# A change to a kernel

A Trainium2 kernel in raw Bass. Each change is traced through the code before it is run; then its result is given, and at the end why.

## The inputs

From the reference program:

~~~python
D_MODEL = 1024
BATCH = 1
SEQ = 256
DEPTH = 1
HEAD_DIM = 64
N_HEADS_DSA = 8
N_HEADS_MOBA = 8
N_IDX_HEADS = 4
IDX_DIM = 64
DSA_TOPK = 256
MOBA_BLOCK = 256
MOBA_TOPK = 3
N_BUCKETS = 32
MAX_DISTANCE = 128
D_FF = 2816
Q_BLOCK = 128
MOBA_Q_CHUNK = 32
EPS = 1e-6
W_DSA = N_HEADS_DSA * HEAD_DIM
W_MOBA = N_HEADS_MOBA * HEAD_DIM
W_IDX_Q = N_IDX_HEADS * IDX_DIM
SPLIT_SIZES = (W_DSA, W_DSA, W_DSA, W_MOBA, W_MOBA, W_MOBA, W_IDX_Q, IDX_DIM, N_IDX_HEADS, 2 * D_MODEL)
SPLIT_POINTS = tuple(int(v) for v in np.cumsum(SPLIT_SIZES)[:-1])
D_IN = int(sum(SPLIT_SIZES))
N_HEADS = 8
V_DIM = 2 * HEAD_DIM
QK_WIDTH = N_HEADS * 2 * HEAD_DIM
ATTN_WIDTH = N_HEADS * V_DIM
LRU_WIDTH = D_MODEL
LRU_BLOCKS = 8
LRU_BLOCK = LRU_WIDTH // LRU_BLOCKS
CONV_WIDTH = 4
LRU_C = 8.0
D_FF_2 = 4 * D_MODEL
IN_WIDTH = 3 * QK_WIDTH // 2 * 0 + QK_WIDTH + QK_WIDTH + ATTN_WIDTH + 2 * LRU_WIDTH + 2 * D_MODEL
_drawn_inputs = setup_inputs
def setup_inputs(seed=0):
    out = dict(first_inputs(seed))
    for name, value in second_inputs(seed + 1).items():
        if name != "x":
            out[name + "_2"] = value
    return out
def setup_inputs(seed=0):
    import zlib
    import numpy as np
    out = dict(_drawn_inputs(seed))
    spreads = {}
    factors = {'ffn1_norm': 3.417,
     'mix_norm': 3.237,
     'b_gate': 4.936,
     'q_norm_dsa': 8.0,
     'k_norm_dsa': 8.0,
     'q_norm_moba': 8.0,
     'k_norm_moba': 8.0,
     'ffn2_norm': 6.012,
     'rel_bias': 3.342,
     'q_norm_g_2': 9.947,
     'k_norm_g_2': 10.338,
     'lambda_q1_2': 8.0,
     'lambda_k1_2': 7.015,
     'lambda_q2_2': 200.0,
     'subln_g_2': 26.92,
     'b_rg_a_2': 200.0,
     'b_rg_x_2': 200.0,
     'lambda_k2_2': 64.0,
     'conv_w_2': 32.592,
     'conv_b_2': 64.0,
     'w_rg_a_2': 64.0,
     'w_rg_x_2': 64.0,
     'lru_lambda_2': 64.0,
     'w_proj_rnn_2': 29.904,
     'norm_mlp_g_2': 8.0,
     'rel_bias_2': 2.867}
    for name, (base, spread) in spreads.items():
        noise = np.random.default_rng([zlib.crc32(name.encode()), seed]).standard_normal(out[name].shape)
        drawn = base * np.exp(spread * noise) if base else spread * noise
        out[name] = __import__('jax').numpy.asarray(drawn.astype(out[name].dtype))
    for name, factor in factors.items():
        out[name] = (out[name] * factor).astype(out[name].dtype)
    return out
~~~

## The kernel

This version passes the check below. Parts that the changes do not touch are left out, as marked.

~~~python
import math
from contextlib import ExitStack
import numpy as np
import concourse.bass as bass
from concourse import mybir
F32 = mybir.dt.float32
F32R = mybir.dt.float32r
U16 = mybir.dt.uint16
ACT = mybir.ActivationFunctionType
ALU = mybir.AluOpType
AX = mybir.AxisListType
P = 128
SEQ = 256
# ... lines 14 to 16 left out
W = 512
# ... lines 18 to 21 left out
NH = 8
# ... lines 23 to 27 left out
GU = 256
# ... lines 29 to 31 left out
SPAN = 3 * P
# ... lines 33 to 96 left out
LOADED = [n for n, kind in enumerate(KINDS) if kind not in OPERAND]
PAIR_AT = [(stage, i) for stage, pairs in enumerate(FIRST_PAIRS + (PAIRS,)) for i in pairs]
# ... lines 99 to 121 left out
M1_STEP = [21 + k for k in range(2 * NH)]
M1_LOGITS = {p: [k for k, q in enumerate(M1_STEP) if max(q - (k == 1), 0) == p] for p in range(M1_STEP[-1] + 1)}
# ... lines 124 to 137 left out
def at(seq, p):
    return seq.index(p) if p in seq else -1
def blocks(seq, p):
    return range(4 * seq.index(p), 4 * seq.index(p) + 4)
def half_of(seq, p):
    return slice(4 * seq.index(p), 4 * seq.index(p) + 4)
# ... lines 144 to 220 left out
def program(nc, a, out):
    ctx = ExitStack()
    with ctx:
# ... lines 224 to 242 left out
        sums = small[:, 56:88]
        inv = small[:, 88:120]
# ... lines 245 to 275 left out
        with scope() as s:
            bias_m = sb("bias_m", [P, NH, SEQ], F32, s)
            bias_a = sb("bias_a", [P, NH, SPAN], F32, s)
# ... lines 279 to 285 left out
            l1 = sb("l1", [P, 4, SPAN], F32, s)
            pt1 = sb("pt1", [P, 4, SPAN], F32, s)
# ... lines 288 to 295 left out
            with scope() as s2:
                idx = sb("idx", [P, NT, 448], F32, s2)
                idxt = sb("idxt", [P, 3, SEQ], F32, s2)
                score = sb("score", [P, SPAN], F32, s2)
                relus = sb("relus", [P, SPAN], F32, s2)
# ... lines 301 to 303 left out
        with scope() as s:
# ... lines 305 to 311 left out
            with scope() as s2:
# ... lines 313 to 316 left out
                l2 = sb("l2", [P, 2, 3, SPAN], F32, s2)
                pt2 = sb("pt2", [P, 2, SPAN], F32, s2)
# ... lines 319 to 365 left out
        S = bank[2:4]
# ... lines 367 to 407 left out
        dve_step = sem("dve_step")
# ... lines 409 to 427 left out
        h_p = sem("h_p")
        m_n = sem("m_n")
# ... lines 430 to 498 left out
        def _(sp_eng):
# ... lines 500 to 681 left out
            def quarter(k):
                t, h = BY_COLUMNS[k]
                cut = slice(h * W, (h + 1) * W)
                sp_eng.dma_start(resid[:, t, cut], x_view[:, t, cut]).then_inc(x_in[k], 16)
# ... lines 686 to 709 left out
            for j, name in enumerate(("conv_w_2", "conv_b_2", "b_rg_a_2", "b_rg_x_2", "lru_lambda_2")):
# ... lines 711 to 717 left out
            for j, name in enumerate(("mix_norm", "ffn2_norm", "norm_mix_g_2", "norm_mlp_g_2")):
# ... lines 719 to 721 left out
            for j, name in enumerate(("q_norm_dsa", "k_norm_dsa", "q_norm_moba", "k_norm_moba",
# ... lines 723 to 733 left out
            for c, (first, width, _) in enumerate(IN1):
# ... lines 735 to 745 left out
                if c == 3:
                    sp_eng.dma_start(bias_a[:, :, 0:SEQ], skewed(0, SEQ)).then_inc(bias_a_in, 16)
                    sp_eng.dma_start(bias_a[:, :, SEQ:SPAN], skewed(0, P)).then_inc(bias_a_in, 16)
# ... lines 749 to 777 left out
            for c, (first, _) in enumerate(IN2):
# ... lines 779 to 791 left out
                if c == 4:
                    for j, name in enumerate(("w_rg_a_2", "w_rg_x_2")):
# ... lines 794 to 832 left out
            for k, (t, first, width) in enumerate(((0, 0, W), (0, W, W), (1, 0, W), (1, W, W // 2),
# ... lines 834 to 839 left out
        def _(pool):
            steps = [0]
            def step(ins):
                steps[0] += 1
                ins.then_inc(pool_step, 1)
                pool.wait_ge(pool_step, steps[0])
            step(nc.gpsimd.memset(ident[:, :], 0.0))
            step(nc.gpsimd.affine_select(out=ident[:, :], in_=ident[:, :], compare_op=ALU.not_equal, fill=1.0,
# ... lines 848 to 855 left out
            def head_rstd(var_sem, rstd_sem, m, first):
                pool.wait_ge(var_sem, m + 1)
                s = slice(8 * (first + m), 8 * (first + m) + 8)
# ... lines 859 to 865 left out
            view = score[:, P:SPAN].rearrange("p (b j) -> p b j", b=2)
# ... lines 867 to 884 left out
            for b in range(8):
                pool.wait_ge(k_trev, 6 if b < 4 else 8)
                for tap in range(TAPS):
# ... lines 888 to 892 left out
                    else:
                        step(nc.gpsimd.tensor_scalar(rg[:, b, :], src, w, 0.0, ALU.mult, ALU.add))
                        ins = nc.gpsimd.tensor_tensor(xc[:, b, :], xc[:, b, :], rg[:, b, :], ALU.add)
                        if tap < TAPS - 1:
                            step(ins)
# ... lines 898 to 914 left out
        def _(act):
            done_by_act = {}
            def step(ins, signal=None):
                signal = act_step if signal is None else signal
                done_by_act[signal] = done_by_act.get(signal, 0) + 1
                ins.then_inc(signal, 1)
                act.wait_ge(signal, done_by_act[signal])
# ... lines 922 to 938 left out
            def split_hi_part(n, part):
# ... lines 940 to 943 left out
                cut = slice(2 * part, 2 * part + 2)
                ins = nc.scalar.activation(hi[s][:, cut, :], raw[r % RING][:, cut, :], ACT.Copy)
# ... lines 946 to 952 left out
            def turned_hi(r, k, dst, gains=None):
                t, b = ROUNDS[r][k]
                act.wait_ge(n_xt, 4 * r + k + 1)
                for j in range(4):
                    if gains is None and j > 0:
                        break
                    kt = slice(4 * b, 4 * b + 4) if gains is None else slice(4 * b + j, 4 * b + j + 1)
# ... lines 960 to 984 left out
            def sum_hi(stage, m):
                act.wait_ge(pairs.s_made, 5 * stage + (3, 5, 4, 6)[m - 1] - 1)
                cut = slice(4 * (m - 1), 4 * m)
                nc.scalar.activation(sums_h[stage][:, cut, :], x_block[m], ACT.Copy).then_inc(pairs.s_hi, 1)
# ... lines 989 to 1016 left out
            def ffn_planes(f, i, t):
# ... lines 1018 to 1020 left out
                cut = slice(i % 2 * GU, i % 2 * GU + GU)
                nc.scalar.activation(halves[:, t, :].rearrange("p (s c) -> p s c", s=2),
                                     hid[:, t, cut].bitcast(U16).rearrange("p (c s) -> p s c", s=2),
# ... lines 1024 to 1241 left out
            def plain_planes(i, t):
# ... lines 1243 to 1245 left out
                step(nc.scalar.activation(hid[:, t, :], (G, X)[i % 2][t][:, :], ACT.Relu, scale=rstd_x[:, t:t + 1]),
                     last.acted)
                step(nc.scalar.activation(hid[:, t, :], hid[:, t, :], ACT.Square))
# ... lines 1249 to 1251 left out
            def square(j, k):
                c = (c11, c21, c22, c12)[k]
                rstd = rstd_x[:, 0:1] if k in (0, 3) else rstd_x[:, 1:2]
                if k == 1:
                    act.wait_ge(used, pair_unit(j, "p4") + 1)
                    step(nc.scalar.activation(c, G[0][:, :], ACT.Relu, scale=rstd), last.acted)
                else:
                    act.wait_ge(pairs.added, 3 * j + (1, 0, 2, 3)[k])
                    step(nc.scalar.activation(c, c, ACT.Relu, scale=rstd))
                step(nc.scalar.activation(c, c, ACT.Square))
# ... lines 1262 to 1339 left out
            def half_squares(k):
                t, h = BY_COLUMNS[k]
                act.wait_ge(x_in[k], 16)
                cut = slice(h * W, (h + 1) * W)
                ins = nc.scalar.activation(xn[:, t, cut], resid[:, t, cut], ACT.Square,
                                           accum_out=(ss_left if h == 0 else ss_x)[:, t:t + 1])
                ins.then_inc(n_left if h == 0 else n_sq, 1)
            def second_hi(part):
# ... lines 1348 to 1352 left out
                cut = slice(2 * part, 2 * part + 2)
                ins = nc.scalar.activation(hi[2][:, cut, :], raw[2][:, cut, :], ACT.Copy)
# ... lines 1355 to 1380 left out
            for p in range(4 * len(IN1)):
# ... lines 1382 to 1390 left out
                if key is not None:
# ... lines 1392 to 1395 left out
                    if kk == "idx":
                        nc.scalar.activation(idxt[:, :, tt * P:(tt + 1) * P],
                                             X[0][:, 0:SPAN].rearrange("p (k c) -> p k c", c=P),
# ... lines 1399 to 1419 left out
                if M1_DOTS <= p < M1_DOTS + NIDX:
# ... lines 1421 to 1424 left out
                    nc.scalar.activation(relus[:, :], S[h % 2][:, 0:SPAN], ACT.Relu,
                                         scale=HD ** -0.5 * NIDX ** -0.5).then_inc(m_relu, 1)
                k = at(M1_STEP, p - 3)
                if k >= 0:
# ... lines 1429 to 1431 left out
                    nc.scalar.activation(pt1[:, k % 4, :], PT[:, 0:SPAN], ACT.Copy).then_inc(m_ptc, 1)
                if u == 1 and kind != "g":
# ... lines 1434 to 1439 left out
                    if kind == "idx":
                        step(nc.scalar.activation(idx[:, t, 0:320], G[t][:, 0:320], ACT.Copy, scale=rstd))
                        step(nc.scalar.activation(idx[:, t, 320:384], G[t][:, 256:320], ACT.Copy, scale=rstd))
# ... lines 1443 to 1460 left out
                k = at(M1_STEP, p - 1)
                if k >= 0:
                    act.wait_ge(h_l, k + 1)
                    for q, s in enumerate((slice(0, SEQ), slice(SEQ, SPAN))):
                        e = nc.scalar.activation(l1[:, k % 4, s], l1[:, k % 4, s], ACT.Exp,
                                                 bias=nmax[:, 2 * k + q:2 * k + q + 1],
                                                 accum_out=sums[:, 2 * k + q:2 * k + q + 1])
                    e.then_inc(h_p, 1)
                j = at(M1_OUT, p)
# ... lines 1470 to 1497 left out
            for p in range(4 * len(IN2)):
# ... lines 1499 to 1502 left out
                if p == 0:
                    for j, name in enumerate(("lambda_q1_2", "lambda_k1_2", "lambda_q2_2", "lambda_k2_2")):
# ... lines 1505 to 1512 left out
                if p == 8:
                    act.wait_ge(k_lamsum, 1)
                    nc.scalar.activation(lam[:, 2:4], lam[:, 0:2], ACT.Exp).then_inc(k_lamexp, 1)
                    step(nc.scalar.activation(sp[:, 0, :], cols[:, C_LAM:C_LAM + 8], ACT.Abs))
                    nc.scalar.activation(sp[:, 1, :], sp[:, 0, :], ACT.Exp, scale=-1.0).then_inc(k_spexp, 1)
                key = key_at(M2_T, p)
                if key is not None and key[0] in (1, 4):
# ... lines 1520 to 1524 left out
                    rows = slice(tt * P, (tt + 1) * P)
                    nc.scalar.activation(k_2[:, 4 * (cc // 3):4 * (cc // 3) + 4, rows], view, ACT.Copy,
                                         scale=cols[:, C_GAIN + 5:C_GAIN + 6]).then_inc(k_trev, 1)
                for h in range(NH):
                    if M2_STEP[2 * h + 1] + 4 == p:
# ... lines 1530 to 1532 left out
                        nc.scalar.activation(pt2[:, h % 2, :], PT[:, 0:SPAN], ACT.Copy).then_inc(k_ptc, 1)
                    if M2_STEP[2 * h + 1] + 5 == p:
                        act.wait_ge(k_pv, h + 1)
                        for tt, o in ((1, O[h % 2][:, P:SEQ]), (0, O[h % 2][:, 0:P])):
                            ins = nc.scalar.activation(xn[:, tt, h * P:(h + 1) * P], o, ACT.Copy,
                                                       scale=inv[:, 4 * h + 1 - tt:4 * h + 2 - tt])
# ... lines 1539 to 1567 left out
                k = at(M2_STEP, p - 1)
                if k >= 0:
                    h, half = k // 2, k % 2
                    act.wait_ge(h_l, 2 * NH + k + 1)
                    for q, s in enumerate((slice(0, SEQ), slice(SEQ, SPAN))):
                        e = nc.scalar.activation(l2[:, half, h % 3, s], l2[:, half, h % 3, s], ACT.Exp,
                                                 bias=nmax[:, 2 * k + q:2 * k + q + 1],
                                                 accum_out=sums[:, 2 * k + q:2 * k + q + 1])
                    e.then_inc(h_p, 1)
# ... lines 1577 to 1584 left out
                m = at(M2_OUT_T, p)
# ... lines 1586 to 1590 left out
                if M2_RI <= p < M2_RI + 8:
                    b = p - M2_RI
                    act.wait_ge(k_ri, b + 1)
                    step(nc.scalar.activation(rg[:, b, :], S[b % 2][:, 0:SEQ], ACT.Sigmoid,
# ... lines 1595 to 1620 left out
            def recurrence_hi(half):
                act.wait_ge(k_rnn, 4 * half + 4)
                act.wait_ge(used, U_P2)
                b = slice(4 * half, 4 * half + 4)
# ... lines 1625 to 1643 left out
        def _(dve):
            steps = [0]
            def step(ins):
                steps[0] += 1
                ins.then_inc(dve_step, 1)
                dve.wait_ge(dve_step, steps[0])
# ... lines 1650 to 1660 left out
            def split_lo_part(n, part, width=W, by_halves=False):
# ... lines 1662 to 1666 left out
                cut = slice(2 * part, 2 * part + 2)
                ins = nc.vector.tensor_tensor(lo[s][:, cut, 0:width], raw[slot(n) % RING][:, cut, 0:width],
                                              hi[s][:, cut, 0:width].bitcast(F32), ALU.subtract)
# ... lines 1670 to 1675 left out
            def turned_lo(r, k, dst_hi, dst, gains=None):
                t, b = ROUNDS[r][k]
                rows = slice(t * P, (t + 1) * P)
                dve.wait_ge(n_xh, 4 * r + k + 1)
                if gains is None:
                    kt = slice(4 * b, 4 * b + 4)
# ... lines 1682 to 1715 left out
            def x_sums(f, first, past):
# ... lines 1717 to 1719 left out
                for count, (dst, left, right, op) in enumerate((
# ... lines 1721 to 1731 left out
            def sum_lo(stage, m):
                dve.wait_ge(pairs.s_hi, 4 * stage + (1, 3, 2, 4)[m - 1])
                cut = slice(4 * (m - 1), 4 * m)
                nc.vector.tensor_tensor(sums_l[stage][:, cut, :], x_block[m], sums_h[stage][:, cut, :].bitcast(F32),
# ... lines 1736 to 1742 left out
            def ffn_hidden(f, i, t):
# ... lines 1744 to 1747 left out
                cut = slice(i % 2 * GU, i % 2 * GU + GU)
                nc.vector.scalar_tensor_tensor(hid[:, t, cut], src[:, GU:2 * GU], rstd_x[:, t:t + 1],
# ... lines 1750 to 2061 left out
            def logits(bank_, dst, bias, k, done):
                for q, (s, b) in enumerate(((slice(0, SEQ), bias[0]), (slice(SEQ, SPAN), bias[1]))):
# ... lines 2064 to 2069 left out
            def gated(q, t, gates, y0, ev, units, per):
# ... lines 2071 to 2079 left out
                else:
                    g = gates[:, t, c * W:(c + 1) * W]
                    step(nc.vector.tensor_tensor(g, src[:, :], g, ALU.mult))
# ... lines 2083 to 2097 left out
                split_lo(base + 2)
                variance(j, 0)
                norm_lo(j, 3)
                variance(j, 1)
            dve.wait_ge(gain0_tr, 1)
            nc.vector.tensor_copy(gain0[:, :], bank[2][:, 0:KT]).then_inc(gain0_done, 1)
            def slot_lo(n, j):
                if j < 3:
                    dve.wait_ge(first_hi, 3 * n + j + 1)
                else:
                    dve.wait_ge(hi_done, n + 1)
                ins = nc.vector.tensor_tensor(lo[n][:, j, :], raw[n][:, j, :], hi[n][:, j, :].bitcast(F32),
                                              ALU.subtract)
                ins.then_inc(first_lo if j < 3 else lo_done, 1)
            def first_turned_lo(k, j):
                t, b = BY_COLUMNS[k]
                if k == 0 and j < 3:
                    dve.wait_ge(first_xh, 1 + j)
                else:
                    dve.wait_ge(n_xh, k + 1)
                kt, rows = 4 * b + j, slice(t * P, (t + 1) * P)
                ins = nc.vector.scalar_tensor_tensor(xl[:, kt, rows], first_bank(k, j)[:, j * P:(j + 1) * P],
                                                     gain0[:, kt:kt + 1], xh[:, kt, rows].bitcast(F32),
                                                     ALU.mult, ALU.subtract)
                ins.then_inc(first_xl if j < 3 else n_xl, 1)
            def first_variance(t):
                dve.wait_ge(n_sq, t + 1)
                nc.vector.scalar_tensor_tensor(var_x[:, t:t + 1], ss_x[:, t:t + 1], 1.0 / D, var_left[:, t:t + 1],
                                               ALU.mult, ALU.add).then_inc(n_var, 1)
            def second_lo(part):
                if part == 0:
                    dve.wait_ge(first_hi, 7)
                else:
                    dve.wait_ge(hi_done, 3)
                cut = slice(2 * part, 2 * part + 2)
                ins = nc.vector.tensor_tensor(lo[2][:, cut, :], raw[2][:, cut, :], hi[2][:, cut, :].bitcast(F32),
                                              ALU.subtract)
                ins.then_inc(first_lo if part == 0 else lo_done, 1)
            first_turned_lo(0, 0)
            slot_lo(0, 0)
            for j in range(1, 4):
                first_turned_lo(0, j)
            for j in range(1, 4):
                slot_lo(0, j)
            for j in range(4):
                first_turned_lo(1, j)
            slot_lo(1, 0)
            for j in range(4):
                first_turned_lo(2, j)
            for j in range(1, 4):
                slot_lo(1, j)
            dve.wait_ge(n_left, 2)
            step(nc.vector.tensor_scalar(var_left, ss_left, 1.0 / D, EPS, ALU.mult, ALU.add))
            for j in range(4):
                first_turned_lo(3, j)
            second_lo(0)
            first_variance(0)
            def constants():
                dve.wait_ge(f_mm, 1)
                step(nc.vector.tensor_copy(cols[:, :], DB[1][0][:, 0:C_ROWS]))
                nc.vector.tensor_copy(ftab[:, 0:SEQ], DB[1][0][0:24, C_ROWS:C_ROWS + SEQ]).then_inc(ftab_done, 1)
                for g, scale in ((C_GAIN, HD ** -0.5), (C_GAIN + 2, HD ** -0.5), (C_GAIN + 4, HD ** -0.5),
                                 (C_SUB, 1.0 - LAMBDA_INIT)):
                    nc.vector.tensor_scalar(cols[:, g:g + 1], cols[:, g:g + 1], scale, None,
                                            ALU.mult).then_inc(cols_done, 1)
                dve.wait_ge(cols_done, 4)
                g = C_GAIN + 2
                nc.vector.tensor_tensor(cols[:, g:g + 1], cols[:, g:g + 1], cols[:, g + 1:g + 2],
                                        ALU.mult).then_inc(cols_done, 1)
                g = C_GAIN + 4
                nc.vector.tensor_tensor(cols[:, g + 1:g + 2], cols[:, g:g + 1], cols[:, g + 1:g + 2],
                                        ALU.mult).then_inc(cols_done, 1)
            ffn(ffns[0], width_of, constants)
            def head_sums(m, red, var, per, groups, col):
                sums_ = ss_q[:, col:col + groups]
                nc.vector.tensor_reduce(sums_, sq.rearrange("p (h c) -> p h c", c=per), AX.X, ALU.add).then_inc(red, 1)
                dve.wait_ge(red, m + 1)
                return nc.vector.tensor_scalar(sums_, sums_, 1.0 / per, EPS, ALU.mult, ALU.add)
            def head_scale(m, t, qn, rstd):
                dve.wait_ge(rstd, m + 1)
# ... lines 2178 to 2183 stand in the diff
                n = U_M1 + p // 2
                if M1_DOTS <= p < M1_DOTS + NIDX:
                    h = p - M1_DOTS
                    dve.wait_ge(m_relu, h + 1)
                    for s, tt in ((slice(0, SEQ), 1), (slice(SEQ, SPAN), 0)):
                        w = idx[:, tt, 384 + h:385 + h]
                        if h == 0:
                            ins = nc.vector.tensor_scalar(score[:, s], relus[:, s], w, None, ALU.mult)
                        else:
                            ins = nc.vector.scalar_tensor_tensor(score[:, s], relus[:, s], w, score[:, s],
                                                                 ALU.mult, ALU.add)
                        ins.then_inc(m_acc, 1)
                    dve.wait_ge(m_acc, 2 * h + 2)
                for k in M1_LOGITS.get(p, ()):
                    dve.wait_ge(h_s, k + 1)
                    if k >= 4:
                        dve.wait_ge(m_pt, k - 3)
                    if k == 0:
                        dve.wait_ge(bias_m_in, 16)
                    if k >= NH:
                        dve.wait_ge(m_masked, k - NH + 1)
                    h = k % NH
                    bias = ((bias_m[:, h, :], bias_m[:, h, P:SEQ]) if k < NH
# ... lines 2207 to 2219 stand in the diff
                    m = 2 * (1, 2, 4, 5).index(c) + t
                    dve.wait_ge(m_sq, m + 1)
                    head_sums(m, m_red, m_var, HD, 8, 8 * m).then_inc(m_var, 1)
                if u == 1 and kind == "g":
                    if c == 7 and t == 0:
                        dve.wait_ge(bgate_in, 16)
                    if t == 0:
                        dve.wait_ge(m_g0, c + 1)
                    else:
                        dve.wait_ge(used, n + 1)
                    col = IN1[c][0] - 3396
                    bg = xn[:, :, :].rearrange("p t c -> p (t c)")[:, col:col + W]
                    nc.vector.scalar_tensor_tensor(gates1[:, t, col:col + W], G[t][:, :], rstd_x[:, t:t + 1], bg,
                                                   ALU.mult, ALU.add).then_inc(m_gadd, 1)
                if M1_TOPK <= p < M1_TOPK + TOPK // 8:
                    if p == M1_TOPK:
                        dve.wait_ge(m_causal, 1)
                    nc.vector.max(top_a, score[:, 0:SEQ])
                    step(nc.vector.max(top_b, score[:, SEQ:SPAN]))
                    nc.vector.match_replace(score[:, 0:SEQ], top_a, score[:, 0:SEQ], TAKEN)
                    step(nc.vector.match_replace(score[:, SEQ:SPAN], top_b, score[:, SEQ:SPAN], TAKEN))
                if p == M1_TOPK + TOPK // 8:
                    step(nc.vector.tensor_scalar(score[:, :], score[:, :], (FILL + TAKEN) / 2, NEG,
                                                 ALU.is_gt, ALU.mult))
                h = at(M1_MASK, p)
                if h >= 0:
                    if h == 0:
                        dve.wait_ge(bias_a_in, 32)
                    nc.vector.tensor_tensor(bias_a[:, h, :], bias_a[:, h, :], score[:, :], ALU.add).then_inc(m_masked, 1)
                j = at(M1_OUT, p)
                if j >= 0:
                    dve.wait_ge(m_oh, j + 1)
                    hi_, lo_ = (mth, mtl) if j < 2 else (ath, atl)
                    cut = slice(2 * (j % 2), 2 * (j % 2) + 2)
                    nc.vector.tensor_tensor(lo_[:, cut, :], O[j % 2][:, :].rearrange("p (k c) -> p k c", c=SEQ),
# ... lines 2255 to 2260 stand in the diff
                dve.wait_ge(m_sig, 1 if q < 2 else 2)
                gates = gates1[:, :, D:2 * D] if q < 2 else gates1[:, :, 0:D]
                for t in range(NT):
                    gated(q, t, gates, b_y0, b_ev, U_B1, 1)
                if q == 2:
                    turned_lo(2, 0, xh, xl)
                    turned_lo(2, 1, xh, xl)
                if q < 3:
                    split_lo(U_B1 + q + 3)
            turned_lo(2, 2, xh, xl)
            turned_lo(2, 3, xh, xl)
            for q in range(3, 6):
                split_lo(U_B1 + q + 3)
                if q == 4:
                    add_out(0, 0, b_y0, U_B1 + 4)
                    add_out(0, 1, b_y0, U_B1 + 4)
            last_columns(2, b_y0, U_B1 + 4, U_F2)
            ffn(ffns[1])
            for p in range(4 * len(IN2)):
                c, u, t = p // 4, p // 2 % 2, p % 2
                kind = IN2[c][1]
                n = U_M2 + p // 2
                if p == 6:
                    dve.wait_ge(lam_in, 64)
                    for j in range(2):
                        ins = nc.vector.tensor_tensor_reduce(pt2[:, 1, j * HD:(j + 1) * HD], lamv[:, 2 * j, :],
                                                             lamv[:, 2 * j + 1, :], 1.0, 0.0, ALU.mult, ALU.add,
                                                             lam[:, j:j + 1])
                    ins.then_inc(k_lamsum, 1)
                if p == 9:
                    dve.wait_ge(k_lamexp, 1)
                    step(nc.vector.tensor_tensor(lam[:, 4:5], lam[:, 3:4], lam[:, 2:3], ALU.subtract))
                    step(nc.vector.tensor_scalar(lam[:, 4:5], lam[:, 4:5], -LAMBDA_INIT, None, ALU.add))
                    dve.wait_ge(k_spexp, 1)
                    e, s, z, y = sp[:, 1, :], sp[:, 0, :], sp[:, 4, :], sp[:, 5, :]
                    step(nc.vector.tensor_scalar(s, e, 2.0, None, ALU.add))
                    step(nc.vector.reciprocal(s, s))
                    step(nc.vector.tensor_tensor(s, s, e, ALU.mult))
                    step(nc.vector.tensor_tensor(z, s, s, ALU.mult))
                    step(nc.vector.tensor_scalar(y, z, 1.0 / 19, None, ALU.mult))
                    for k in range(8, 0, -1):
                        step(nc.vector.scalar_tensor_tensor(y, y, 1.0 / (2 * k + 1), z, ALU.add, ALU.mult))
                    step(nc.vector.scalar_tensor_tensor(y, y, 1.0, s, ALU.add, ALU.mult))
                    step(nc.vector.tensor_scalar(s, cols[:, C_LAM:C_LAM + 8], -1.0, 0.0, ALU.mult, ALU.max))
                    step(nc.vector.scalar_tensor_tensor(y, y, 2.0, s, ALU.mult, ALU.add))
                    nc.vector.tensor_scalar(sp[:, 2, :], y, -LRU_C, None, ALU.mult)
                    nc.vector.tensor_scalar(sp[:, 3, :], y, LRU_C, None, ALU.mult)
                k = at(M2_STEP, p)
                if k >= 0:
                    h, half = k // 2, k % 2
                    dve.wait_ge(h_s, 2 * NH + k + 1)
                    if h >= 3:
                        dve.wait_ge(k_pt, h - 2)
                    if k == 0:
                        dve.wait_ge(bias_2_in, 16)
                    logits(S[k % 2], l2[:, half, h % 3, :], (bias_2[:, h, :], bias_2[:, h, P:SEQ]), k, h_l)
                for h in range(NH):
                    if M2_STEP[2 * h + 1] + 2 == p:
                        dve.wait_ge(h_p, 2 * NH + 2 * h + 2)
                        cut = slice(4 * h % 32, 4 * h % 32 + 4)
                        step(nc.vector.reciprocal(inv[:, cut], sums[:, cut]))
                        c1 = inv[:, 4 * h + 2:4 * h + 4]
                        step(nc.vector.scalar_tensor_tensor(c1, c1, lam[:, 4:5], sums[:, 4 * h:4 * h + 2],
                                                            ALU.mult, ALU.mult))
                        for q, s in enumerate((slice(0, SEQ), slice(SEQ, SPAN))):
                            zero = l2[:, 0, h % 3, s]
                            ins = nc.vector.scalar_tensor_tensor(zero, l2[:, 1, h % 3, s],
                                                                 inv[:, 4 * h + 2 + q:4 * h + 3 + q],
                                                                 zero, ALU.mult, ALU.add)
                        ins.then_inc(k_comb, 1)
                if u == 1 and kind in ("q", "k"):
                    m = 2 * (0, 1, 3, 4).index(c) + t
                    dve.wait_ge(k_sq, m + 1)
                    head_sums(m, k_red, k_var, HD, 8, 8 * m).then_inc(k_var, 1)
                if p >= 1 and (p - 1) // 4 in (0, 1, 3, 4) and (p - 1) // 2 % 2 == 1:
                    head_scale(2 * (0, 1, 3, 4).index((p - 1) // 4) + (p - 1) % 2, (p - 1) % 2, k_qn, k_rstd)
                if u == 1 and kind == "gn":
                    if t == 0:
                        dve.wait_ge(k_g0, c + 1)
                    else:
# ... lines 2341 to 2355 left out
                m = at(M2_OUT_T, p)
                if m >= 0:
                    dve.wait_ge(k_oh, m + 1)
                    cut = (slice(4 * (m % 2), 4 * (m % 2) + 4), slice(m // 2 * P, (m // 2 + 1) * P))
                    nc.vector.scalar_tensor_tensor(otl[:, cut[0], cut[1]],
                                                   X[1][:, :].rearrange("p (k c) -> p k c", c=P),
                                                   cols[:, C_SUB:C_SUB + 1], oth[:, cut[0], cut[1]].bitcast(F32),
# ... lines 2363 to 2382 left out
                if p in M2_MULT:
                    b = slice(2 * M2_MULT.index(p), 2 * M2_MULT.index(p) + 2)
                    dve.wait_ge(k_decay, M2_MULT.index(p) // 2 + 1)
                    dve.wait_ge(k_ix, 8)
                    step(nc.vector.tensor_tensor(xc[:, b, :], rg[:, b, :], rg[:, b, :], ALU.mult))
# ... lines 2388 to 2399 left out
            def recurrence_lo(half):
                b = slice(4 * half, 4 * half + 4)
# ... lines 2402 to 2441 left out
        def _(pe):
            def use(n):
                pe.wait_ge(lo_done, n + 1)
            def portion(n, t, dst, st_hi, st_lo, kt0, first, last, width=W, behind_first=None, onto=False):
                rows = slice(t * P, (t + 1) * P)
# ... lines 2447 to 2500 left out
            def very_first(f):
                for k, (t, u) in enumerate(BY_COLUMNS):
# ... lines 2503 to 2581 left out
            def ffn_down(f, i):
# ... lines 2583 to 2589 left out
                for t in range(NT):
                    rows = slice(t * P, (t + 1) * P)
# ... lines 2592 to 2665 left out
            def last_down(i, b):
# ... lines 2667 to 2671 left out
                for t in range(NT):
                    rows = slice(t * P, (t + 1) * P)
                    full, left, right = slice(0, W), slice(0, W // 2), slice(W // 2, W)
# ... lines 2675 to 2682 left out
                    for k, h, cut in order:
                        kt = 4 * (i % 2) + 2 * b + k
                        sh, sl = last_hh[:, kt, rows], last_hl[:, kt, rows]
                        wh, wl = hi[s][:, 2 * k + h, cut], lo[s][:, 2 * k + h, cut]
                        aside = cut == right
                        begin = i == 0 and b == 0 and k == 0 or aside and k == 0
                        end = final and k == 1
                        dst = X[0][:, left] if aside else DB[t][h][:, cut]
# ... lines 2691 to 2693 left out
                        if end and ((t, h) != (1, 1) or cut == left):
# ... lines 2695 to 2714 left out
            def pair_scores(qt, qb, kt, kb, done):
                upper, lower = slice(0, HD), slice(HD, 2 * HD)
                nc.tensor.matmul(S[0][:, 0:SEQ], qt[upper, qb, P:SEQ], kt[upper, kb, :], start=True, stop=True)
                nc.tensor.matmul(S[1][:, 0:SEQ], qt[lower, qb, P:SEQ], kt[lower, kb, :], start=True, stop=True)
                nc.tensor.matmul(S[0][:, SEQ:SPAN], qt[upper, qb, 0:P], kt[upper, kb, 0:P],
                                 start=True, stop=True).then_inc(done, 1)
                nc.tensor.matmul(S[1][:, SEQ:SPAN], qt[lower, qb, 0:P], kt[lower, kb, 0:P],
                                 start=True, stop=True).then_inc(done, 1)
            def pair_values(v, k):
# ... lines 2724 to 2726 left out
                whole, late = slice(first, first + SEQ), slice(first + P, first + SEQ)
                left, right = slice(h * HD, h * HD + HD), slice(h * HD + HD, h * HD + 2 * HD)
# ... lines 2729 to 2731 left out
                nc.tensor.matmul(o[0:HD, late], v[:, 1, left], one[:, SEQ:SPAN],
                                 start=False, stop=True).then_inc(m_pv, 1)
                nc.tensor.matmul(o[HD:P, late], v[:, 1, right], two[:, SEQ:SPAN],
# ... lines 2735 to 2743 left out
            for p in range(4 * len(IN1)):
# ... lines 2745 to 2790 left out
                k = at(M1_STEP, p)
# ... lines 2792 to 2802 left out
                k = at(M1_STEP, p - 5)
# ... lines 2804 to 2812 left out
                k = at(M1_STEP, p - 3)
                if k >= 0:
                    pe.wait_ge(m_n, k + 1)
                    if k >= 1:
                        pe.wait_ge(m_ptc, k)
                    for j, b in enumerate((2, 0, 1)):
                        ins = nc.tensor.transpose(PT[:, j * P:(j + 1) * P], l1[:, k % 4, b * P:(b + 1) * P],
# ... lines 2820 to 2857 left out
            for p in range(4 * len(IN2)):
# ... lines 2859 to 2888 left out
                k = at(M2_STEP, p)
# ... lines 2890 to 2901 left out
                for h in range(NH):
# ... lines 2903 to 2910 left out
                    if M2_STEP[2 * h + 1] + 5 == p:
# ... lines 2912 to 2918 left out
                        cut = slice(h * P, (h + 1) * P)
                        o = O[h % 2]
                        nc.tensor.matmul(o[:, P:SEQ], pt2[:, h % 2, 0:P], v2[:, 0, cut], start=True, stop=False)
                        nc.tensor.matmul(o[:, P:SEQ], pt2[:, h % 2, P:SEQ], v2[:, 1, cut], start=False, stop=True)
                        nc.tensor.matmul(o[:, 0:P], pt2[:, h % 2, SEQ:SPAN], v2[:, 0, cut],
# ... lines 2924 to 2936 left out
                m = at(M2_OUT_T, p)
# ... lines 2938 to 2992 left out
~~~

## The check

Each version is built for the chip and then run in the instruction-level simulator with its race detector on. The run must end, and the outputs must be finite and agree with the reference within bounds. A version can fail by a data race, a semaphore race, a deadlock, NaN or inf, wrong values, a read of memory that it has not written, or a refusal by the build. The simulator fills memory that was never written with NaN and refuses most reads of bytes that still belong to an earlier tile. The race detector takes semaphore waits and drains, with what follows from them, as order. Queue order serves between TensorE's matmuls and transposes, except in the row-tile case below; on another engine it does not order a compute instruction's write after an earlier compute instruction's read, whatever the distance. It also counts as data races, when nothing orders them, two engines on one PSUM bank and 32-partition quadrant, reads included; two matmuls from different row tiles of one tiling mode into one bank and quadrant; and two Pool instructions in which different Q7 cores both read or both write the same 16 partitions, the cores being counted from each operand's start partition. A wait on an engine's compute instruction covers its earlier compute instructions. Most reads of SBUF or PSUM bytes last written under another tensor's name are refused, padding included.

## Change 1, to the kernel above

~~~diff
--- before.py
+++ after.py
@@ -2178,6 +2178,13 @@
                 rows = hid[:, t, :].rearrange("p (h c) -> p h c", c=HD)
                 r = rstd_q[:, 8 * m:8 * m + 8].unsqueeze(2).to_broadcast([P, 8, HD])
                 nc.vector.tensor_tensor(rows, rows, r, ALU.mult).then_inc(qn, 1)
+            def normalise(k):
+                dve.wait_ge(h_p, k + 1)
+                step(nc.vector.reciprocal(inv[:, 2 * k:2 * k + 2], sums[:, 2 * k:2 * k + 2]))
+                for q, cut in enumerate((slice(0, SEQ), slice(SEQ, SPAN))):
+                    ins = nc.vector.tensor_scalar(l1[:, k % 4, cut], l1[:, k % 4, cut],
+                                                  inv[:, 2 * k + q:2 * k + q + 1], None, ALU.mult)
+                ins.then_inc(m_n, 1)
             for p in range(4 * len(IN1)):
                 c, u, t = p // 4, p // 2 % 2, p % 2
                 kind = IN1[c][2]
@@ -2207,13 +2214,8 @@
                             else (bias_a[:, h, 0:SEQ], bias_a[:, h, SEQ:SPAN]))
                     logits(S[k % 2], l1[:, k % 4, :], bias, k, h_l)
                 k = at(M1_STEP, p - 2)
-                if k >= 0:
-                    dve.wait_ge(h_p, k + 1)
-                    step(nc.vector.reciprocal(inv[:, 2 * k:2 * k + 2], sums[:, 2 * k:2 * k + 2]))
-                    for q, cut in enumerate((slice(0, SEQ), slice(SEQ, SPAN))):
-                        ins = nc.vector.tensor_scalar(l1[:, k % 4, cut], l1[:, k % 4, cut],
-                                                      inv[:, 2 * k + q:2 * k + q + 1], None, ALU.mult)
-                    ins.then_inc(m_n, 1)
+                if k >= 1:
+                    normalise(k)
                 if p >= 1 and (p - 1) // 4 in (1, 2, 4, 5) and (p - 1) // 2 % 2 == 1:
                     head_scale(2 * (1, 2, 4, 5).index((p - 1) // 4) + (p - 1) % 2, (p - 1) % 2, m_qn, m_rstd)
                 if u == 1 and kind in "qk":
@@ -2255,6 +2257,8 @@
                                             hi_[:, cut, :].bitcast(F32), ALU.subtract).then_inc(m_ol, 1)
                 if p == 2:
                     variance(1, 1)
+                if p == M1_STEP[0] + 1:
+                    normalise(0)
                 mixing_split(split_lo_half, U_M1, p)
             split_lo_half(U_B1 + 2, 1)
             for q in range(4):
~~~

### Trace

1. The hunks, in order.
 - Hunk 1 adds a nested function `normalise(k)` on the Vector queue. It waits on `h_p`, touches `inv`, `sums` and `l1[:, k % 4]`, steps `dve_step` and increments `m_n`.
 - Hunk 2 replaces the inline block under `k = at(M1_STEP, p - 2)` by `if k >= 1: normalise(k)`. The buffers and semaphores are the same, and k = 0 is no longer served there.
 - Hunk 3 adds `if p == M1_STEP[0] + 1: normalise(0)` near the end of the loop body, before `mixing_split(split_lo_half, U_M1, p)`.

2. Body of hunk 1 against the removed lines. It has the same wait `h_p >= k + 1`, the same reciprocal under `step`, the same two `tensor_scalar` with the same slices, and the same `ins.then_inc(m_n, 1)`. The parameter k replaces the loop variable. `inv`, `sums`, `l1`, `step`, `h_p` and `m_n` are names the old block used in the same function. Operands and shapes do not change, so legality on the Vector engine is as before: fp32 tensors in SBUF with a [P, 1] scalar.

3. Which trips run it? `M1_STEP = [21 + k for k in range(2 * NH)]` gives 21 to 36.
 - Before, `at(M1_STEP, p - 2)` gave k = 0 at p = 23, k = 1 at p = 24, a middle k = 8 at p = 31 and k = 15 at p = 38.
 - Now k = 1 to 15 run at p = 24 to 38 as before. At p = 23 the index is 0 and is skipped. Outside the range `at` gives -1, which is also skipped.
 - `M1_STEP[0] + 1` is 22, met once, so `normalise(0)` runs at the end of p = 22.
 - The total stays 16 increments of `m_n`, in the order 0, 1, ..., 15. PE's `pe.wait_ge(m_n, k + 1)` still means rows 0 to k. The variable k left by the condition is not read later in the printed trip before being set again.

4. Is row 0 ready at p = 22? `M1_LOGITS` uses `max(q - (k == 1), 0)`: k = 0 gives 21, k = 1 gives 22 - 1 = 21, k = 2 gives 23. So DVE makes logits 0 and 1 at p = 21 and none at p = 22. ACT runs `k = at(M1_STEP, p - 1)`, so exponent 0 belongs to ACT's p = 22, after `act.wait_ge(h_l, 1)`. That increment comes from logits 0 on DVE at p = 21, earlier in DVE's own queue. The direct chain DVE p = 21, ACT p = 22, DVE end of p = 22 has no loop.

5. Can a longer loop close through ACT? The new order makes three things on DVE wait for exponent 0 that did not before: `mixing_split` of p = 22, any score work at the start of p = 23, and logits 2 at p = 23. A deadlock needs ACT to require one of those before exponent 0.
 - At p = 22, c = 5, u = 1, t = 0. The list `(1, 2, 4, 5).index(c)` puts c = 5 among the q/k units, with m = 6. DVE already waits in this trip for `m_sq >= 7`, which must come from ACT's work on this unit. The passing code therefore gets ACT through that square without the DVE split of p = 22, provided the square stands in ACT's u == 1 block before the exponent, as the printed order suggests.
 - PE's product for the unit had to exist by then, so it needs no later split either.
 - Exponent 0 waits only for `h_l >= 1` in its printed lines; logits 2 gives the third increment.
 - The old block at p = 23 stood before `head_scale` for m = 6, so exponent 0 could never have depended on `head_scale` or on anything after it.
 - What remains are ACT's left-out lines 1443 to 1460 before the exponent, and the ACT copies earlier in p = 22. No printed line there waits for DVE's split of p = 22. For the split itself, DVE needs the matching hi half from ACT; placing the DVE wait earlier does not hold ACT back, because ACT's exponent does not wait for the split in any printed line.

 No cycle is found.

6. PE side: can PE be held? PE transposes row 0 at `at(M1_STEP, p - 3)`, p = 24, after `m_n >= 1`. The signal now comes earlier. Scores for k = 2 need S[0] free, which logits 0 frees at p = 21. If PE runs on into later trips waiting for a split, that split is delayed only until ACT's exponent 0, whose inputs PE had delivered before (`h_s >= 1` was met at DVE p = 21).

7. Data order on `l1[:, 0]`. Writers are logits 0 (DVE), then the exponents (ACT, both halves, `h_p` on the second), then `normalise(0)` (DVE); the PE transpose reads it after `m_n`. `h_p >= 1` covers both exponents and both `accum_out` columns of `sums[:, 0:2]`, as a wait on a compute instruction covers that engine's earlier compute instructions. ACT waited for `h_l`, so logits 0 is ordered as well. The next writer of slot 0 is logits 4 at p = 25, behind `dve.wait_ge(m_pt, 1)`. The order of slot 0 is unaffected by the move.

8. Data order on `inv[:, 0:2]`. `sums` is `small[:, 56:88]` and `inv` is `small[:, 88:120]`, which are disjoint. The Trainium skill's Vector page warns that a [P, 1] statistic used as the next op's scalar can be read stale without a semaphore. Here `step` increments and waits on `dve_step` before the scaling, so that closes. In the printed mixing code of the loop over `IN1`, `inv` is read only by these same normalisations.

9. New neighbours. Before the moved block at p = 22 is `head_sums`, whose two operations go to `ss_q`, with possible top-k, mask or output work on `score`, `bias_a` and `mtl`. After it comes `mixing_split`, writing weight `lo` planes. None shares bytes with `inv`, `sums` or `l1[:, 0]`.

10. What leaves with the old place? At p = 23 the wait `h_p >= 1` and the `dve_step` wait after logits 2 are gone. Did a later access lean on that drain?
 - Next comes `head_scale` for m = 6, writing `hid[:, 0, :]` behind `dve.wait_ge(rstd, m + 1)`. Logits 2 touches S[0], `l1[:, 2]`, `bias_m`, and by its left-out lines `nmax`, not `hid`.
 - The next logits, k = 3 at p = 24, uses S[1], `l1[:, 3]` and other columns.
 - `normalise(1)` at p = 24 takes a step again before any reuse, and logits 2's own signal is `h_l`.
 - `h_p >= 1` is passed earlier now, so the order against ACT still holds at p = 23.

 The removal loses nothing that a printed access needs.

11. Semaphores. `m_n`, `dve_step` and `m_var` keep one incrementing engine each. The `steps` count follows program text in trip order, so each wait asks for exactly the count issued so far. No increment changes owner.

12. Weighing. The change hoists one normalisation by less than one trip, with unchanged operands and signals. The riskiest access is the read of `sums[:, 0:2]` and `l1[:, 0]` at the end of p = 22, closed by `dve.wait_ge(h_p, k + 1)` on ACT's exponent of its own p = 22. A residual hang risk sits only in left-out ACT lines before that exponent. The forecast is that the version passes.

Verdict before the run: it passes the check (chance of passing: 92 in 100).

### Result

The version passed the check.

## Why change 1 passed

A near version failed with a data race:

~~~text
RaceCondition: Single-core race (core 0)
WRITE(l1) without proper synchronization with prior op READ(l1) which is PE instruction #1163, but this WRITE is only synchronized with PE instructions through #1148.
Prior Instruction I-6148 :  PE Matmult out=[dt.float32@bank7_set+128:[[512, 128], [1, 128]]] in=[dt.float32@ident_set:[[128, 128], [1, 128]], dt.float32@l1_set:[[1536, 128], [1, 128]]] start_tensor_calc=True stop_tensor_calc=True is_transpose=True tile_size=(128, 128) tile_position=(0, 0) 
[cut]
~~~

From that version to this one:

~~~diff
--- before.py
+++ after.py
@@ -2215,12 +2215,4 @@
                     logits(S[k % 2], l1[:, k % 4, :], bias, k, h_l)
                 k = at(M1_STEP, p - 2)
-                if k >= 0:
-                    dve.wait_ge(h_p, k + 1)
-                    step(nc.vector.reciprocal(inv[:, 2 * k:2 * k + 2], sums[:, 2 * k:2 * k + 2]))
-                    for q, cut in enumerate((slice(0, SEQ), slice(SEQ, SPAN))):
-                        ins = nc.vector.tensor_scalar(l1[:, k % 4, cut], l1[:, k % 4, cut],
-                                                      inv[:, 2 * k + q:2 * k + q + 1], None, ALU.mult)
-                    ins.then_inc(m_n, 1)
-                k = at(M1_STEP, p - 2)
                 if k >= 1:
                     normalise(k)
~~~

The likeliest place to break was the pairing of each scaling of an `l1` row with one `m_n` signal. PE transposes row k after `pe.wait_ge(m_n, k + 1)`, so every write that normalises the row must precede its single increment.

The guard `if k >= 1:` keeps this right: row 0 is scaled once, by `normalise(0)` at p = 22, and rows 1 to 15 once each at p = 24 to 38, giving 16 increments in row order. Inside `normalise`, `h_p` orders the scaling after ACT's exponents. Slot reuse is held by `dve.wait_ge(m_pt, k - 3)`.

The near version kept the inline block under `if k >= 0:` as well. Row 0 was signalled at p = 22, then scaled and signalled again at p = 23. The printed wait on PE in between, `dve.wait_ge(h_s, k + 1)` for logits 2, covers scores and not PE's transpose of row 0, which PE issues at p = 24. Rows 1 to 15 were also scaled and signalled twice. The message reports a write to `l1` not ordered after a PE transpose's read of `l1`. The operand prints no offset and matches j = 1, b = 0 in slot 0, so likely row 0 against the second scaling; the cut text does not name the writer.

The rule, from the check's statement and the message: a write needs a wait ordering it after an earlier read on another engine.

On a chip. No chip run of this version is shown, and a pass in the simulator leaves that open.

The trace in hindsight. The forecast was right. Step 3 decided it: `normalise(0)` runs once, rows 1 to 15 follow at p = 24 to 38, and 16 increments keep `m_n >= k + 1` meaning rows 0 to k. Steps 7 and 8 close the data order around that. Step 5 rested partly on left-out ACT lines before exponent 0, and step 10 on the left-out body of `logits`; the pass settles both doubts for the simulator, including the residual hang named in step 12.

To carry over. When a block that scales a buffer in place and signals a counting semaphore is moved into a helper and one trip is hoisted, check that each row is scaled and signalled exactly once, before the consumer's matching count.
